# A change to a kernel

A Trainium2 kernel in Tile. Each change is traced through the code before it is run; then its result is given, and at the end why.

## The inputs

From the reference program:

~~~python
D_MODEL = 1024
BATCH = 1
SEQ = 512
DEPTH = 2
CHUNK = 64
D_A = D_MODEL // 2
S5_H = 16
S5_G = D_A // S5_H
S5_P = 64
DT_MIN = 1e-3
DT_MAX = 1e-1
D_B = D_MODEL - D_A
POOL_WINDOWS = (2, 4, 8, 16)
POOL_GROUPS = len(POOL_WINDOWS)
POOL_C = D_B // POOL_GROUPS
SB_HEADS = 16
SB_HEAD_DIM = D_MODEL // SB_HEADS
SB_BLOCK = 128
N_EXPERTS = 16
N_EXPERT_GROUPS = 4
EXPERTS_PER_GROUP = N_EXPERTS // N_EXPERT_GROUPS
TOP_K = 2
D_EXPERT = 512
PLE_DIM = 256
DEEPNORM_ALPHA = (2 * DEPTH) ** 0.25
DEEPNORM_BETA = (8 * DEPTH) ** -0.25
LN_EPS = 1e-5
N_EVEN = (DEPTH + 1) // 2
N_ODD = DEPTH // 2
kernel_name = 'hybrid_s5_pool_stickbreak_moe_trunk'
F32 = jnp.float32
~~~

The reference program's inputs, by name, type and shape:

~~~text
x: float32 [1, 512, 1024]
p: float32 [2, 1, 512, 256]
ab_w_in: float32 [1, 1024, 1024]
s5_lambda_re: float32 [1, 32, 64]
s5_lambda_im: float32 [1, 32, 64]
s5_log_dt: float32 [1, 32]
s5_b_re: float32 [1, 32, 64, 16]
s5_b_im: float32 [1, 32, 64, 16]
s5_c_re: float32 [1, 32, 16, 64]
s5_c_im: float32 [1, 32, 16, 64]
s5_d: float32 [1, 32, 16]
s5_w_glu: float32 [1, 512, 512]
pool_w: float32 [1, 4, 128, 128]
pool_scale: float32 [1, 512]
ab_w_out: float32 [1, 1024, 1024]
sb_w_qkv: float32 [1, 1024, 3072]
sb_w_out: float32 [1, 1024, 1024]
ln_mix_g: float32 [2, 1024]
ln_mix_b: float32 [2, 1024]
ln_ffn_g: float32 [2, 1024]
ln_ffn_b: float32 [2, 1024]
router_w: float32 [1024, 16]
router_bias: float32 [16]
moe_w1: float32 [2, 16, 1024, 512]
moe_w3: float32 [2, 16, 1024, 512]
moe_w2: float32 [2, 16, 512, 1024]
ple_w_proj: float32 [2, 256, 1024]
ple_w_gate: float32 [2, 1024, 1024]
~~~

## The kernel

This version passes the check below. Parts that the changes do not touch are left out, as marked.

~~~python
import math
from contextlib import ExitStack
import concourse.bass as bass
import concourse.tile as tile
from concourse import mybir
F32 = mybir.dt.float32
F32R = mybir.dt.float32r
BF = mybir.dt.bfloat16
I32 = mybir.dt.int32
AF = mybir.ActivationFunctionType
OP = mybir.AluOpType
AX = mybir.AxisListType
D = 1024
S = 512
NT = 4
KB = 8
ALPHA = 4.0 ** 0.25
EPS = 1e-5
NE = 16
NR = 17
RING = 6
NH = 5
GATES = (-1, 6, 9, 13)
NEG = -1e30
def dram(ap, offset, dims):
    return bass.AP(tensor=ap.tensor, offset=ap.offset + offset, ap=dims)
class Trunk:
    def __init__(self, ctx, tc, I, out, dbg=None, stop=99):
        self.tc, self.nc, self.I, self.out = tc, tc.nc, I, out
        self.dbgs = dbg or {}
        self.stop = stop
        self.cp = ctx.enter_context(tc.tile_pool(name="cp", bufs=1))
        self.sb = ctx.enter_context(tc.tile_pool(name="sb", bufs=1))
        self.ps = ctx.enter_context(tc.tile_pool(name="ps", bufs=1, space=bass.MemoryType.PSUM))
        self.dp = ctx.enter_context(tc.tile_pool(name="dp", bufs=1, space=bass.MemoryType.DRAM))
        self.queue = []
        self.loaded = 0
        self.used = 0
        self.raws = {}
    def dbg(self, name, ap):
        if name in self.dbgs:
            self.nc.sync.dma_start(self.dbgs[name], ap)
    def slot(self, name, dt=F32):
        return self.sb.tile([128, 2048], dt, tag="raw", bufs=NR, name=name)
    def half4(self, name, dt=F32):
        return self.sb.tile([128, 1024], dt, tag="h", bufs=NH, name=name)
    def bank(self, tag, name):
        return self.ps.tile([128, 512], F32, tag=tag, bufs={"A": 4, "B": 2, "T": 2}[tag], name=name)
    def half(self, name, part):
        return self.slot(f"{name}{part}", F32R).rearrange("p (k t) -> p k t", k=4)
    def xt_pair(self, name):
        return [self.half(name, a) for a in ("h0", "h1", "l0", "l1")]
    def op(self, X, kb, sl=slice(None)):
        return X[kb // 4][:, kb % 4, sl], X[2 + kb // 4][:, kb % 4, sl]
    def ring_pair(self, name):
        h = self.sb.tile([128, 1024], F32R, tag="wh", bufs=RING, name=name + "h")
        l = self.sb.tile([128, 1024], F32R, tag="wl", bufs=RING, name=name + "l")
        return h, l
    def split(self, hi, lo, src):
        self.nc.scalar.activation(hi, src, AF.Copy)
        self.nc.vector.tensor_tensor(lo, src, hi.bitcast(F32), op=OP.subtract)
    def mm3(self, out, s, m, first, last):
        t = self.nc.tensor
        t.matmul(out, s[0], m[0], start=first, stop=False)
        t.matmul(out, s[0], m[1], start=False, stop=False)
        t.matmul(out, s[1], m[0], start=False, stop=last)
    def plan(self, ap, k, n):
        self.queue.append((ap, k, n))
        return len(self.queue) - 1
    def prefetch(self, upto):
        while self.loaded < min(upto, len(self.queue)):
            ap, k, n = self.queue[self.loaded]
            t = self.slot(f"raw{self.loaded}")
            self.nc.sync.dma_start(t[:, :k * n].rearrange("p (k n) -> p k n", k=k),
                                   ap.rearrange("(k p) n -> p k n", p=128))
            self.raws[self.loaded] = t
            self.loaded += 1
    def weights(self, ahead):
        i = self.used
        self.prefetch(i + 1 + ahead)
        self.used += 1
        ap, k, n = self.queue[i]
        raw = self.raws.pop(i)
        kh = min(k, 1024 // n)
        out = []
        for a in range(0, k, kh):
            h, l = self.ring_pair(f"w{i}_{a}")
            self.split(h[:, :kh * n], l[:, :kh * n], raw[:, a * n:(a + kh) * n])
            h, l = (t[:, :kh * n].rearrange("p (k n) -> p k n", k=kh) for t in (h, l))
            out += [(h[:, q, :], l[:, q, :]) for q in range(kh)]
        return out
    def consts(self):
        nc, cp = self.nc, self.cp
        jp = self.slot("jp", I32)[:, :128]
        nc.gpsimd.iota(jp, pattern=[[1, 128]], base=0, channel_multiplier=-1)
        self.ident = cp.tile([128, 128], F32, name="ident")
        nc.vector.tensor_scalar(self.ident, jp, 0.0, None, op0=OP.is_equal)
        self.jp = jp
        self.mhalf = cp.tile([128, 1], F32, name="mhalf")
        nc.vector.memset(self.mhalf, -0.5)
    def late_consts(self):
        nc, cp, jp = self.nc, self.cp, self.jp
        self.tri = cp.tile([128, 128], BF, name="tri")
        nc.vector.tensor_scalar(self.tri, jp, -0.5, None, op0=OP.is_gt)
        self.ones = cp.tile([128, 128], BF, name="ones")
        nc.vector.memset(self.ones, 1.0)
        self.slotrow = cp.tile([128, 128], BF, name="slotrow")
        nc.gpsimd.iota(self.slotrow, pattern=[[1, 128]], base=1, channel_multiplier=0,
                       allow_small_or_imprecise_dtypes=True)
        self.identb = cp.tile([128, 128], BF, name="identb")
        nc.vector.tensor_scalar(self.identb, self.ident, -30000.0, None, op0=OP.mult)
        self.padv = cp.tile([128, 1], F32, name="padv")
        nc.gpsimd.iota(self.padv, pattern=[[1, 1]], base=6000, channel_multiplier=1,
                       allow_small_or_imprecise_dtypes=True)
        self.tokv = cp.tile([128, NT, 2], F32, name="tokv")
        nc.gpsimd.iota(self.tokv, pattern=[[256, NT], [1, 2]], base=1, channel_multiplier=2,
                       allow_small_or_imprecise_dtypes=True)
        self.w16 = cp.tile([128, 16], F32, name="w16")
        nc.gpsimd.iota(self.w16, pattern=[[-1, 16]], base=16, channel_multiplier=0,
                       allow_small_or_imprecise_dtypes=True)
        self.ii = cp.tile([32, 16], F32, name="ii")
        nc.vector.tensor_tensor(self.ii, self.ident[0:32, 0:16], self.ident[0:32, 16:32], op=OP.add)
        self.rbias = cp.tile([128, 16], F32, name="rbias")
        nc.gpsimd.dma_start(self.rbias, dram(self.I["router_bias"], 0, [[0, 128], [1, 16]]))
        self.icnt = cp.tile([128, 16], F32, name="icnt")
        nc.gpsimd.iota(self.icnt, pattern=[[1, 16]], base=1, channel_multiplier=0, allow_small_or_imprecise_dtypes=True)
        nc.vector.reciprocal(self.icnt, self.icnt)
    def transposes(self, xt, i, X):
        nc = self.nc
        for hf in range(2):
            p = self.bank("T", "pT")
            for k in range(4):
                kb = hf * 4 + k
                nc.tensor.transpose(p[:, k * 128:(k + 1) * 128], xt[:, kb * 128:(kb + 1) * 128], self.ident)
            sl = (slice(None), slice(None), slice(i * 128, (i + 1) * 128))
            self.split(X[hf][sl], X[2 + hf][sl], p.rearrange("p (k t) -> p k t", k=4))
    def load_x(self, src, name):
        out = []
        for a in range(2):
            t = self.slot(f"{name}{a}").rearrange("p (i d) -> p i d", i=2)
            for i in range(2):
                r = (2 * a + i) * 128
                self.nc.sync.dma_start(t[:, i, :], src[r:r + 128, :])
                out.append(t[:, i, :])
        return out
    def cmul(self, outr, outi, ar, ai, br, bi, t1, t2, conj=False):
        v = self.nc.vector
        v.tensor_tensor(t1, ar, br, op=OP.mult)
        v.tensor_tensor(t2, ai, bi, op=OP.mult)
        v.tensor_tensor(outr, t1, t2, op=OP.add if conj else OP.subtract)
        v.tensor_tensor(t1, ai, br, op=OP.mult)
        v.tensor_tensor(t2, ar, bi, op=OP.mult)
        v.tensor_tensor(outi, t1, t2, op=OP.subtract if conj else OP.add)
    def s5_load(self):
        nc, I = self.nc, self.I
# ... lines 156 to 162 left out
        ldt = self.cp.tile([16, 2], F32, name="ldt")
# ... lines 164 to 176 left out
        self.dsk = self.cp.tile([128, 4], F32, name="dsk")
        nc.scalar.dma_start(self.dsk, dram(I["s5_d"], 0, [[1, 128], [128, 4]]))
        self.psc = self.cp.tile([128, 4], F32, name="psc")
        nc.scalar.dma_start(self.psc, dram(I["pool_scale"], 0, [[1, 128], [128, 4]]))
    def s5_prep1(self):
# ... lines 182 to 186 left out
        def col():
            n[0] += 1
            return sm[:, n[0] - 1, :]
# ... lines 190 to 192 left out
        pT = self.bank("T", "pT")
# ... lines 194 to 216 left out
        L = sml[:, 1024:1312].rearrange("p (a l g) -> p a l g", a=2, l=9)
# ... lines 218 to 279 left out
        pt = self.slot("s5P").rearrange("p (a g c) -> p a g c", a=2, g=16)
# ... lines 281 to 296 left out
    def s5_prep3(self):
# ... lines 298 to 303 left out
        CT = self.bsl[:, 1024:1536].rearrange("p (a g h) -> p a g h", a=2, g=16)
# ... lines 305 to 307 left out
        M = [self.slot(f"s5M{a}").rearrange("p (g l h) -> p g l h", g=16, l=8) for a in range(2)]
# ... lines 309 to 319 left out
    def s5_prep4(self):
        nc, v = self.nc, self.nc.vector
        self.T = [self.slot(f"s5T{a}").rearrange("p (g x) -> p g x", g=16) for a in range(2)]
# ... lines 323 to 325 left out
        kd = self.dp.tile([16, 4096], F32, name="kd")
# ... lines 327 to 345 left out
    def mixer0(self):
        nc, I = self.nc, self.I
        v = nc.vector
        self.prefetch(1)
        xt = self.load_x(I["x"][0], "x0_")
# ... lines 351 to 358 left out
        U = self.slot("U").rearrange("p (g c) -> p g c", g=32)
        ud = self.dp.tile([512, 512], F32, name="ud")
        def win_block(w, o):
            p = self.bank("A", "pA")
            for kb in range(KB):
                s = tuple(t[:, o * 128:(o + 1) * 128] for t in w[kb])
                self.mm3(p, s, self.op(xp, kb), kb == 0, kb == KB - 1)
            return p
# ... lines 367 to 385 left out
        P = self.P
# ... lines 387 to 442 left out
        Y = self.slot("Ysb").rearrange("p (q j g h) -> p q j g h", q=2, j=8, g=8)
# ... lines 444 to 497 left out
        self.xt = self.load_x(I["x"][0], "x0r_")
        self.out_proj(cat, 0, (1, 0))
    def proj_x(self, ps, i, X, ws, order=range(KB)):
        ts = slice(i * 128, (i + 1) * 128)
        order = list(order)
        for kb in order:
            self.mm3(ps, self.op(X, kb, ts), ws[kb], kb == order[0], kb == order[-1])
    def mixer1(self):
        nc, v = self.nc, self.nc.vector
        gp = nc.gpsimd
        X = self.xt_pair("x2T")
# ... lines 509 to 511 left out
        st = [{}, {}]
        def vproj(hh):
            w = self.weights(1) + self.weights(1)
            vs = self.slot(f"v{hh}").rearrange("p (i d) -> p i d", i=NT)
            for i in range(NT):
                p = self.bank("A", "pA")
                self.proj_x(p, i, X, w)
                nc.scalar.activation(vs[:, i], p, AF.Copy)
            return vs
        def qkv():
            w = self.weights(1)
            Q = self.half("Q", "S")
# ... lines 524 to 533 left out
            H, L = self.half("K", "H"), self.half("K", "L")
# ... lines 535 to 547 left out
        def attend(hh, pg, vs, qk):
            Q, H, L = qk
# ... lines 550 to 596 left out
    def out_proj(self, cat, layer, khs):
        nc, v = self.nc, self.nc.vector
        xt = self.xt
        self.ln_setup("ln_mix", layer)
        self.st = st = self.cp.tile([128, NT, 12], F32, tag="st", bufs=2, name=f"st{layer}m")
        self.load_p(layer)
        self.split_p(layer)
        def finish(nh, i, ps):
            h = slice(nh * 512, (nh + 1) * 512)
            v.scalar_tensor_tensor(xt[i][:, h], xt[i][:, h], ALPHA, ps, op0=OP.mult, op1=OP.add)
            v.bn_stats(st[:, i, nh * 6:(nh + 1) * 6], xt[i][:, h])
        ps = [self.bank("A", "pA") for _ in range(NT)]
        for n, kh in enumerate(khs):
# ... lines 610 to 616 left out
        ws = {}
        for kh in khs:
            for k, w in enumerate(self.weights(4)):
                ws[kh * 4 + k] = w
        for i in range(NT):
            p = self.bank("A", "pA")
            self.proj_x(p, i, cat, ws, [kh * 4 + k for kh in khs for k in range(4)])
            finish(1, i, p)
            self.ln_finish(xt[i], st[:, i], f"{layer}m{i}")
    def load_p(self, layer):
        t = self.slot(f"pn{layer}")
        self.pn = t[:, :1024].rearrange("p (i d) -> p i d", i=NT)
        self.rraw = t[:, 1024:1024 + KB * 16].rearrange("p (k e) -> p k e", k=KB)
        self.nc.scalar.dma_start(self.rraw, self.I["router_w"].rearrange("(k p) e -> p k e", p=128))
        self.nc.scalar.dma_start(self.pn, self.I["p"][layer, 0].rearrange("(i p) d -> p i d", p=128))
    def split_p(self, layer):
        pT = self.slot(f"pT{layer}", F32R).rearrange("p (a k t) -> p a k t", a=2, k=2)
        for k in range(2):
            p = self.bank("T", "pT")
            for i in range(NT):
                self.nc.tensor.transpose(p[:, i * 128:(i + 1) * 128], self.pn[:, i, k * 128:(k + 1) * 128], self.ident)
            self.split(pT[:, 0, k, :], pT[:, 1, k, :], p)
        self.pT = pT
        self.rwa = self.half4("rwa", F32R)[:, :KB * 32].rearrange("p (k a e) -> p k a e", k=KB, a=2)
        self.split(self.rwa[:, :, 0, :], self.rwa[:, :, 1, :], self.rraw)
    def ln_setup(self, nm, layer):
        t = self.slot(f"{nm}{layer}").rearrange("p (a d) -> p a d", a=2)
        for a, s in enumerate("gb"):
            self.nc.gpsimd.dma_start(t[:, a, :], dram(self.I[f"{nm}_{s}"], layer * D, [[0, 128], [1, D]]))
        self.lng, self.lnb = t[:, 0, :], t[:, 1, :]
    def ln_finish(self, x, st, name):
        nc, v = self.nc, self.nc.vector
        mv = self.cp.tile([128, 4], F32, tag="mv", bufs=4, name="mv" + name)
        v.bn_aggr(mv[:, 0:2], st)
        v.tensor_scalar(mv[:, 2:3], mv[:, 1:2], EPS, None, op0=OP.add)
        nc.gpsimd.tensor_tensor(mv[:, 3:4], mv[:, 2:3], self.mhalf, op=OP.pow)
        v.scalar_tensor_tensor(x, x, mv[:, 0:1], self.lng, op0=OP.subtract, op1=OP.mult)
        v.scalar_tensor_tensor(x, x, mv[:, 3:4], self.lnb, op0=OP.mult, op1=OP.add)
    def route(self, X, layer):
        nc, v, cp = self.nc, self.nc.vector, self.cp
        rt = self.half4("rt")
        pr = self.bank("B", "pB")
        for kb in range(KB):
            nc.tensor.matmul(pr[:32], self.rwa[:, kb].rearrange("p a e -> p (a e)"), self.op(X, kb)[0],
                             start=(kb == 0), stop=False)
            nc.tensor.matmul(pr[:16], self.rwa[:, kb, 0], self.op(X, kb)[1],
                             start=False, stop=(kb == KB - 1))
        rs = rt[:32, 0:512]
        v.tensor_copy(rs, pr[:32])
        pl = self.bank("T", "pT")
        for i in range(NT):
            nc.tensor.matmul(pl[:, i * 16:(i + 1) * 16], rs[:, i * 128:(i + 1) * 128], self.ii, start=True, stop=True)
        off = [512]
        def f(*shape):
            n = 1
            for x in shape:
                n *= x
            o = off[0]
            off[0] += n
            names = "abc"[:len(shape)]
            ap = rt[:, o:o + n]
            if len(shape) > 1:
                pat = " ".join(names)
                ap = ap.rearrange(f"p ({pat}) -> p {pat}", **{c: x for c, x in zip(names, shape)})
            return ap
        sc, sel = f(NT, 16), f(NT, 16)
        nc.scalar.activation(sc, pl[:, :64].rearrange("p (a b) -> p a b", a=NT), AF.Sigmoid)
        v.tensor_tensor(sel, sc, self.rbias[:, None, :].to_broadcast([128, NT, 16]), op=OP.add)
        s4 = sel.rearrange("p a (g e) -> p (a g) e", g=4)
        mx, mn = f(16, 2), f(16, 2)
        v.tensor_tensor(mx, s4[:, :, 0:4:2], s4[:, :, 1:4:2], op=OP.max)
        v.tensor_tensor(mn, s4[:, :, 0:4:2], s4[:, :, 1:4:2], op=OP.min)
        t1, t2, t3 = f(NT, 4), f(NT, 4), f(NT, 4)
        fl = lambda ap: ap.rearrange("p a b -> p (a b)")
        v.tensor_tensor(fl(t1), mx[:, :, 0], mx[:, :, 1], op=OP.max)
        v.tensor_tensor(fl(t2), mx[:, :, 0], mx[:, :, 1], op=OP.min)
# ... lines 693 to 698 left out
        v.tensor_reduce(red, t1, AX.X, OP.max)
        v.tensor_tensor(t1, t1, red.to_broadcast(bc4), op=OP.is_equal)
        v.tensor_tensor(t1, t1, self.w16[:, None, 0:4].to_broadcast(bc4), op=OP.mult)
        v.tensor_reduce(red, t1, AX.X, OP.max)
        v.tensor_tensor(t1, t1, red.to_broadcast(bc4), op=OP.is_equal)
        v.tensor_scalar(t2, t1, -1.0, -NEG, op0=OP.add, op1=OP.mult)
        sm = f(NT, 16)
        ge = lambda ap: ap.rearrange("p a (g e) -> p (a g) e", g=4)
        b44 = [128, 16, 4]
        v.tensor_tensor(ge(sm), ge(sel), fl(t1)[:, :, None].to_broadcast(b44), op=OP.mult)
        v.tensor_tensor(ge(sm), ge(sm), fl(t2)[:, :, None].to_broadcast(b44), op=OP.add)
        m = f(2, NT, 16)
        e16 = f(NT, 16)
        for k in range(2):
            v.tensor_reduce(red, sm, AX.X, OP.max)
            v.tensor_tensor(e16, sm, red.to_broadcast(bc16), op=OP.is_equal)
            v.tensor_tensor(e16, e16, self.w16[:, None, :].to_broadcast(bc16), op=OP.mult)
            v.tensor_reduce(red, e16, AX.X, OP.max)
            v.tensor_tensor(m[:, k], e16, red.to_broadcast(bc16), op=OP.is_equal)
            if k == 0:
                v.scalar_tensor_tensor(sm, m[:, 0], 2 * NEG, sm, op0=OP.mult, op1=OP.add)
        mb = cp.tile([128, NT, 16], BF, tag="mb", bufs=1, name=f"mb{layer}")
        v.tensor_tensor(mb, m[:, 0], m[:, 1], op=OP.add)
        pp = self.bank("T", "pT")
        for i in range(NT):
            o = pp[:, i * 16:(i + 1) * 16]
            for q in range(i):
                nc.tensor.matmul(o, self.ones, mb[:, q, :], start=(q == 0), stop=False)
            nc.tensor.matmul(o, self.tri, mb[:, i, :], start=(i == 0), stop=True)
        for q in range(NT):
            nc.tensor.matmul(pp[:, 64:80], self.ones, mb[:, q, :], start=(q == 0), stop=(q == NT - 1))
        v.tensor_reduce(red[:, 0], pp[:, 64:80], AX.X, OP.max)
        self.flag = cp.tile([128, 1], I32, tag="flag", bufs=2, name=f"flag{layer}")
        v.tensor_scalar(self.flag, red[:, 0], 128.5, None, op0=OP.is_gt)
        keep = cp.tile([128, 2, NT, 17], F32, tag="keep", bufs=1, name=f"keep{layer}")
        pos = keep[:, :, :, 16:17]
        self.gates = gt = cp.tile([128, 3, NT, 1], F32, tag="gates", bufs=2, name=f"gates{layer}")
        for k in range(2):
            v.tensor_tensor(e16, m[:, k], pp[:, :64].rearrange("p (a b) -> p a b", a=NT), op=OP.mult)
            v.tensor_reduce(pos[:, k], e16, AX.X, OP.add)
        self.pos = pos
        self.val = val = keep[:, :, :, :16]
        for k in range(2):
            v.tensor_tensor(val[:, k], m[:, k], self.tokv[:, :, k:k + 1].to_broadcast(bc16), op=OP.mult)
        self.ix, self.iy = self.lists(0, f"{layer}")
        for k in range(2):
            v.tensor_tensor(e16, m[:, k], sc, op=OP.mult)
            v.tensor_reduce(gt[:, k], e16, AX.X, OP.add)
        v.tensor_tensor(gt[:, 2], gt[:, 0], gt[:, 1], op=OP.add)
        v.reciprocal(gt[:, 2], gt[:, 2])
        for k in range(2):
            v.tensor_tensor(gt[:, k], gt[:, k], gt[:, 2], op=OP.mult)
    def lists(self, base, name, oh=None, pl=None):
        nc, v, cp = self.nc, self.nc.vector, self.cp
        pos = self.pos
        if base:
            pos = cp.tile([128, 2, NT, 1], F32, tag="pos", bufs=1, name="pos" + name)
            v.tensor_scalar(pos, self.pos, -float(base), None, op0=OP.add)
        oh = (self.half4("oh") if oh is None else oh).rearrange("p (x s) -> p x s", x=8)
        pl = self.bank("T", "pT") if pl is None else pl
        for k in range(2):
            for i in range(NT):
                x = k * NT + i
                v.tensor_scalar(oh[:, x], self.slotrow, pos[:, k, i], None, op0=OP.is_equal)
                nc.tensor.matmul(pl[:, :16], oh[:, x], self.val[:, k, i], start=(x == 0), stop=(x == 2 * NT - 1))
        ix = cp.tile([128, 16], I32, tag="ix", bufs=2, name="ix" + name)
        iy = cp.tile([128, 16], I32, tag="iy", bufs=2, name="iy" + name)
        pf = cp.tile([128, 16], F32, tag="pf", bufs=1, name="pf" + name)
        v.tensor_scalar(pf, pl[:, :16], 0.5, self.padv, op0=OP.is_lt, op1=OP.mult)
        v.scalar_tensor_tensor(iy, pl[:, :16], -1.0, pf, op0=OP.add, op1=OP.add)
        v.tensor_scalar(ix, iy, 1, None, op0=OP.logical_shift_right)
        return ix, iy
    def ffn(self, layer, last):
        nc, v = self.nc, self.nc.vector
        xt = self.xt
        X = self.xt_pair(f"x{layer}T")
        xd = self.dp.tile([S, D], F32, name=f"xd{layer}")
        yd = self.dp.tile([2 * S, D], F32, name=f"yd{layer}")
        pT = self.pT
        xgs = self.slot(f"xg{layer}").rearrange("p (a d) -> p a d", a=2)
        nc.gpsimd.memset(xgs, 0.0)
        for i in range(NT):
            nc.gpsimd.dma_start(xd[i * 128:(i + 1) * 128, :], xt[i])
            self.transposes(xt[i], i, X)
        self.prefetch(self.used + 2 * GATES.count(-1) + 7)
        self.route(X, layer)
        def gather(e):
            nc.gpsimd.indirect_dma_start(
                out=xgs[:, e % 2, :], out_offset=None, in_=xd[:, :],
                in_offset=bass.IndirectOffsetOnAxis(ap=self.ix[:, e:e + 1], axis=0),
                bounds_check=S - 1, oob_is_err=False)
        gather(0)
        gather(1)
        def ple(p, i, w):
            ts = slice(i * 128, (i + 1) * 128)
            for k in range(2):
                self.mm3(p, (pT[:, 0, k, ts], pT[:, 1, k, ts]), w[k], k == 0, k == 1)
        LA = 6
        def gate(c):
            w = self.weights(LA)
            wp = self.weights(LA)
            cs = slice(c * 256, (c + 1) * 256)
            for b in range(2):
                p = self.bank("A" if c < ng else "B", "pG").rearrange("p (i n) -> p i n", i=2)
                for i in range(2):
                    self.proj_x(p[:, i], 2 * b + i, X, w)
                sg = self.half4("sg")[:, :512].rearrange("p (i n) -> p i n", i=2)
                nc.scalar.activation(sg, p, AF.Sigmoid)
                p = self.bank("B", "pB").rearrange("p (i n) -> p i n", i=2)
                for i in range(2):
                    ple(p[:, i], 2 * b + i, wp)
                v.tensor_tensor(sg, sg, p, op=OP.mult)
                for i in range(2):
                    x = xt[2 * b + i][:, cs]
                    v.scalar_tensor_tensor(x, x, ALPHA, sg[:, i], op0=OP.mult, op1=OP.add)
        ng = GATES.count(-1)
        for c in range(ng):
            gate(c)
        def load_g(e):
            g = self.slot(f"g{layer}_{e}", F32R).rearrange("p (a k t) -> p a k t", a=2, k=KB)
            for hf in range(2):
                p = self.bank("T", "pT")
                for k in range(4):
                    kb = hf * 4 + k
                    nc.tensor.transpose(p[:, k * 128:(k + 1) * 128], xgs[:, e % 2, kb * 128:(kb + 1) * 128], self.ident)
                ks = slice(hf * 4, hf * 4 + 4)
                self.split(g[:, 0, ks], g[:, 1, ks], p.rearrange("p (k t) -> p k t", k=4))
            if e + 2 < NE:
                gather(e + 2)
            return g
        def up(g, hh, kh):
            for a in range(2):
                w = self.weights(LA)
                for k in range(4):
                    kb = kh * 4 + k
                    self.mm3(hh[a], (g[:, 0, kb], g[:, 1, kb]), w[k], kb == 0, kb == KB - 1)
        def act(hh):
            sg = self.half4("sg")[:, :512]
            nc.scalar.activation(sg, hh[0], AF.Silu)
            v.tensor_tensor(sg, sg, hh[1], op=OP.mult)
            return sg
        def down(e, sg):
            sT = self.half4("sT", F32R).rearrange("p (a k t) -> p a k t", a=2, k=4)
            p = self.bank("T", "pT")
            for k in range(4):
                nc.tensor.transpose(p[:, k * 128:(k + 1) * 128], sg[:, k * 128:(k + 1) * 128], self.ident)
            self.split(sT[:, 0], sT[:, 1], p.rearrange("p (k t) -> p k t", k=4))
            ysb = self.half4("ysb")
            for nh in range(2):
                w = self.weights(LA)
                py = self.bank("B", "pB")
                for k in range(4):
                    self.mm3(py, (sT[:, 0, k], sT[:, 1, k]), w[k], k == 0, k == 3)
                nc.scalar.activation(ysb[:, nh * 512:(nh + 1) * 512], py, AF.Copy)
            nc.gpsimd.indirect_dma_start(
                out=yd[:, :], out_offset=bass.IndirectOffsetOnAxis(ap=self.iy[:, e:e + 1], axis=0),
                in_=ysb, in_offset=None, bounds_check=2 * S - 1, oob_is_err=False)
        g = load_g(0)
        hh = [self.bank("A", "pA"), self.bank("A", "pA")]
        up(g, hh, 0)
        gn = load_g(1)
        up(g, hh, 1)
        for e in range(NE):
            LA = 6 if e <= GATES[-1] else 10
            sg = act(hh)
            if e + 1 < NE:
                hn = [self.bank("A", "pA"), self.bank("A", "pA")]
                up(gn, hn, 0)
                hh = hn
            down(e, sg)
            if e in GATES:
                gate(GATES.index(e))
            if e + 1 < NE:
                g = gn
                if e + 2 < NE:
                    gn = load_g(e + 2)
                up(g, hh, 1)
        self.overflow(layer, xd, yd)
        self.ln_setup("ln_ffn", layer)
        st = self.cp.tile([128, NT, 12], F32, tag="st", bufs=2, name=f"st{layer}f")
        for i in range(NT):
            yt = self.slot(f"yt{layer}")
            nc.gpsimd.dma_start(yt, yd[i * 256:(i + 1) * 256, :].rearrange("(p a) d -> p (a d)", a=2))
            for k in range(2):
                v.scalar_tensor_tensor(xt[i], yt[:, k * D:(k + 1) * D], self.gates[:, k, i], xt[i],
                                       op0=OP.mult, op1=OP.add)
            for nh in range(2):
                v.bn_stats(st[:, i, nh * 6:(nh + 1) * 6], xt[i][:, nh * 512:(nh + 1) * 512])
            self.ln_finish(xt[i], st[:, i], f"{layer}f{i}")
            if last:
                nc.gpsimd.dma_start(self.out[i * 128:(i + 1) * 128, :], xt[i])
    def overflow(self, layer, xd, yd):
        nc, v, I = self.nc, self.nc.vector, self.I
        rv = nc.values_load(self.flag[0:1, 0:1], min_val=0, max_val=1,
                            skip_runtime_bounds_check_because="a comparison gives 0 or 1")
        with self.tc.If(rv > 0):
            xs = self.slot("xs").rearrange("p (k t) -> p k t", k=16)
            xo = self.slot("xo")
            xo, yo = xo[:, :D], xo[:, D:]
            wb = [self.slot(f"wo{a}") for a in range(2)]
            so = self.half4("so")[:, :512]
            id2 = self.sb.tile([128, 2], I32, tag="id2", bufs=1, name="id2")
            hh = [self.bank("A", "pA"), self.bank("A", "pA")]
            pt = self.bank("T", "pT")
            py = self.bank("B", "pB")
            nc.gpsimd.memset(xo, 0.0)
            for kk in range(1, NT):
                ix, iy = self.lists(kk * 128, f"o{layer}_{kk}", wb[0][:, :1024], pt)
                ld = self.dp.tile([128, 32], I32, name=f"ld{layer}_{kk}")
                nc.gpsimd.dma_start(ld[:, :16], ix)
                nc.gpsimd.dma_start(ld[:, 16:], iy)
                with self.tc.For_i(0, NE) as e:
                    for a in range(2):
                        nc.gpsimd.dma_start(id2[:, a:a + 1], ld[:, bass.ds(e + 16 * a, 1)])
                    nc.gpsimd.indirect_dma_start(
                        out=xo, out_offset=None, in_=xd[:, :],
                        in_offset=bass.IndirectOffsetOnAxis(ap=id2[:, 0:1], axis=0),
                        bounds_check=S - 1, oob_is_err=False)
                    for hf in range(2):
                        for k in range(4):
                            kb = hf * 4 + k
                            nc.tensor.transpose(pt[:, k * 128:(k + 1) * 128], xo[:, kb * 128:(kb + 1) * 128], self.ident)
                        v.tensor_copy(xs[:, hf * 4:hf * 4 + 4, :], pt.rearrange("p (k t) -> p k t", k=4))
                    for a, nm in enumerate(("moe_w1", "moe_w3")):
                        for kh in range(2):
                            w = wb[kh].rearrange("p (k n) -> p k n", k=4)
                            nc.sync.dma_start(w, I[nm][layer, bass.ds(e, 1), kh * 512:(kh + 1) * 512, :].rearrange(
                                "o (k p) n -> p (o k) n", p=128))
                            for k in range(4):
                                kb = kh * 4 + k
                                nc.tensor.matmul(hh[a], xs[:, kb, :], w[:, k, :], start=(kb == 0), stop=(kb == KB - 1))
                    nc.scalar.activation(so, hh[0], AF.Sigmoid)
                    v.tensor_tensor(so, so, hh[0], op=OP.mult)
                    v.tensor_tensor(so, so, hh[1], op=OP.mult)
                    for k in range(4):
                        nc.tensor.transpose(pt[:, k * 128:(k + 1) * 128], so[:, k * 128:(k + 1) * 128], self.ident)
                    v.tensor_copy(xs[:, 8:12, :], pt.rearrange("p (k t) -> p k t", k=4))
                    for nh in range(2):
                        w = wb[nh].rearrange("p (k n) -> p k n", k=4)
                        nc.sync.dma_start(w, I["moe_w2"][layer, bass.ds(e, 1), :, nh * 512:(nh + 1) * 512].rearrange(
                            "o (k p) n -> p (o k) n", p=128))
                        for k in range(4):
                            nc.tensor.matmul(py, xs[:, 8 + k, :], w[:, k, :], start=(k == 0), stop=(k == 3))
                        v.tensor_copy(yo[:, nh * 512:(nh + 1) * 512], py)
                    nc.gpsimd.indirect_dma_start(
                        out=yd[:, :], out_offset=bass.IndirectOffsetOnAxis(ap=id2[:, 1:2], axis=0),
                        in_=yo, in_offset=None, bounds_check=2 * S - 1, oob_is_err=False)
    def plan_mixer0(self):
        I = self.I
        win = I["ab_w_in"][0]
        for c in range(4):
            self.plan(win[:, c * 256:(c + 1) * 256], 8, 256)
        self.plan(I["s5_w_glu"][0], 4, 512)
        self.plan(I["pool_w"][0].rearrange("g c d -> (g c) d"), 4, 128)
        self.plan_out(I["ab_w_out"][0], (1, 0))
    def plan_out(self, wo, khs):
        for nh in range(2):
            for kh in khs:
                self.plan(wo[kh * 512:(kh + 1) * 512, nh * 512:(nh + 1) * 512], 4, 512)
    def plan_mixer1(self):
        wq = self.I["sb_w_qkv"][0]
        def v(hh):
            for kh in range(2):
                self.plan(wq[kh * 512:(kh + 1) * 512, 2048 + hh * 512:2048 + (hh + 1) * 512], 4, 512)
        def qk(hh, pg):
            for a in range(2):
                c = a * 1024 + hh * 512 + pg * 256
                self.plan(wq[:, c:c + 256], 8, 256)
        v(0)
# ... lines 968 to 973 left out
    def plan_ffn(self, layer):
        I = self.I
        wg = I["ple_w_gate"][layer]
        wp = I["ple_w_proj"][layer]
        def gate(c):
            self.plan(wg[:, c * 256:(c + 1) * 256], 8, 256)
            self.plan(wp[:, c * 256:(c + 1) * 256], 2, 256)
        def up(e, kh):
            for n in ("moe_w1", "moe_w3"):
                self.plan(I[n][layer, e, kh * 512:(kh + 1) * 512, :], 4, 512)
        for c in range(GATES.count(-1)):
            gate(c)
        up(0, 0)
        up(0, 1)
        for e in range(NE):
            if e + 1 < NE:
                up(e + 1, 0)
            for nh in range(2):
                self.plan(I["moe_w2"][layer, e, :, nh * 512:(nh + 1) * 512], 4, 512)
            if e in GATES:
                gate(GATES.index(e))
            if e + 1 < NE:
                up(e + 1, 1)
    def build(self):
        nc = self.nc
        self.consts()
        if self.stop == 10:
            self.plan_ffn(0)
            self.late_consts()
            self.xt = self.load_x(self.I["x"][0], "xq")
            self.load_p(0)
            self.split_p(0)
            self.ffn(0, True)
            return
        if self.stop == 20:
            self.plan_mixer1()
            self.late_consts()
            self.xt = self.load_x(self.I["x"][0], "xq")
            self.mixer1()
            for i in range(NT):
                nc.sync.dma_start(self.out[i * 128:(i + 1) * 128, :], self.xt[i])
            return
        self.plan_mixer0()
        if self.stop > 30:
# ... lines 1018 to 1021 left out
        if "x1" in self.dbgs:
            for i in range(NT):
                nc.sync.dma_start(self.dbgs["x1"][i * 128:(i + 1) * 128, :], self.xt[i])
            return
        self.ffn(0, False)
        self.mixer1()
        self.ffn(1, True)
def trunk(tc, I, out, dbg=None, stop=99):
    with ExitStack() as ctx:
        Trunk(ctx, tc, I, out, dbg, stop).build()
_INS = ['x', 'p', 'ab_w_in', 's5_lambda_re', 's5_lambda_im', 's5_log_dt', 's5_b_re', 's5_b_im', 's5_c_re', 's5_c_im',
        's5_d', 's5_w_glu', 'pool_w', 'pool_scale', 'ab_w_out', 'sb_w_qkv', 'sb_w_out', 'ln_mix_g', 'ln_mix_b',
        'ln_ffn_g', 'ln_ffn_b', 'router_w', 'router_bias', 'moe_w1', 'moe_w3', 'moe_w2', 'ple_w_proj', 'ple_w_gate']
def kernel(**inputs):
    import numpy as _np
    import concourse.bacc as _bacc
    from concourse.bass_utils import run_bass_kernel_spmd as _run
    nc = _bacc.Bacc("TRN2", target_bir_lowering=False, num_devices=1)
    arrays, aps = {}, {}
    for name in _INS:
        a = _np.ascontiguousarray(inputs[name])
        arrays[f"in_{name}_dram"] = a
        aps[name] = nc.dram_tensor(f"in_{name}_dram", a.shape, mybir.dt.from_np(a.dtype), kind="ExternalInput").ap()
    out = nc.dram_tensor("out_0_dram", (1, S, D), F32, kind="ExternalOutput").ap()
    with tile.TileContext(nc) as tc:
        trunk(tc, aps, out[0])
    r = _run(nc, [arrays], core_ids=[0])
    return r.results[0]["out_0_dram"]
~~~

## The check

Each version is built for the chip and then run in the instruction-level simulator with its race detector on. The run must end, and the outputs must be finite and agree with the reference within bounds. A version can fail by a data race, a semaphore race, a deadlock, NaN or inf, wrong values, a read of memory that it has not written, or a refusal by the build. The simulator fills memory that was never written with NaN and refuses most reads of bytes that still belong to an earlier tile. Tile gives a tile its slot at its first write; tiles of one tag take their slots in the order in which the code first writes them, while other ready work may be reordered; a deadlock over slots is found when the kernel is built.

## Change 1, to the kernel above

~~~diff
--- before.py
+++ after.py
@@ -20,7 +20,8 @@
 NR = 17
 RING = 6
 NH = 5
-GATES = (-1, 6, 9, 13)
+GATES = (-1, 5, 9, 14)
+OVER = 11
 NEG = -1e30
 def dram(ap, offset, dims):
     return bass.AP(tensor=ap.tensor, offset=ap.offset + offset, ap=dims)
@@ -740,7 +741,9 @@
         self.val = val = keep[:, :, :, :16]
         for k in range(2):
             v.tensor_tensor(val[:, k], m[:, k], self.tokv[:, :, k:k + 1].to_broadcast(bc16), op=OP.mult)
-        self.ix, self.iy = self.lists(0, f"{layer}")
+        tiles = self.list_tiles("m")
+        self.ix, self.iy = tiles[:2]
+        self.lists(0, tiles)
         for k in range(2):
             v.tensor_tensor(e16, m[:, k], sc, op=OP.mult)
             v.tensor_reduce(gt[:, k], e16, AX.X, OP.add)
@@ -748,11 +751,16 @@
         v.reciprocal(gt[:, 2], gt[:, 2])
         for k in range(2):
             v.tensor_tensor(gt[:, k], gt[:, k], gt[:, 2], op=OP.mult)
-    def lists(self, base, name, oh=None, pl=None):
-        nc, v, cp = self.nc, self.nc.vector, self.cp
+    def list_tiles(self, tag):
+        t = self.cp.tile([128, 32], I32, tag="ix" + tag, bufs=1, name="ix" + tag)
+        pf = self.cp.tile([128, 16], F32, tag="pf" + tag, bufs=1, name="pf" + tag)
+        return t[:, :16], t[:, 16:], pf
+    def lists(self, base, tiles, oh=None, pl=None):
+        nc, v = self.nc, self.nc.vector
         pos = self.pos
+        ix, iy, pf = tiles
         if base:
-            pos = cp.tile([128, 2, NT, 1], F32, tag="pos", bufs=1, name="pos" + name)
+            pos = pf[:, 8:].rearrange("p (k i o) -> p k i o", k=2, o=1)
             v.tensor_scalar(pos, self.pos, -float(base), None, op0=OP.add)
         oh = (self.half4("oh") if oh is None else oh).rearrange("p (x s) -> p x s", x=8)
         pl = self.bank("T", "pT") if pl is None else pl
@@ -761,13 +769,9 @@
                 x = k * NT + i
                 v.tensor_scalar(oh[:, x], self.slotrow, pos[:, k, i], None, op0=OP.is_equal)
                 nc.tensor.matmul(pl[:, :16], oh[:, x], self.val[:, k, i], start=(x == 0), stop=(x == 2 * NT - 1))
-        ix = cp.tile([128, 16], I32, tag="ix", bufs=2, name="ix" + name)
-        iy = cp.tile([128, 16], I32, tag="iy", bufs=2, name="iy" + name)
-        pf = cp.tile([128, 16], F32, tag="pf", bufs=1, name="pf" + name)
         v.tensor_scalar(pf, pl[:, :16], 0.5, self.padv, op0=OP.is_lt, op1=OP.mult)
         v.scalar_tensor_tensor(iy, pl[:, :16], -1.0, pf, op0=OP.add, op1=OP.add)
         v.tensor_scalar(ix, iy, 1, None, op0=OP.logical_shift_right)
-        return ix, iy
     def ffn(self, layer, last):
         nc, v = self.nc, self.nc.vector
         xt = self.xt
@@ -787,7 +791,12 @@
                 out=xgs[:, e % 2, :], out_offset=None, in_=xd[:, :],
                 in_offset=bass.IndirectOffsetOnAxis(ap=self.ix[:, e:e + 1], axis=0),
                 bounds_check=S - 1, oob_is_err=False)
+        def scatter(e, src):
+            nc.gpsimd.indirect_dma_start(
+                out=yd[:, :], out_offset=bass.IndirectOffsetOnAxis(ap=self.iy[:, e:e + 1], axis=0),
+                in_=src, in_offset=None, bounds_check=2 * S - 1, oob_is_err=False)
         gather(0)
+        scatter(NE - 1, xgs[:, 1, :])
         gather(1)
         def ple(p, i, w):
             ts = slice(i * 128, (i + 1) * 128)
@@ -837,76 +846,105 @@
             nc.scalar.activation(sg, hh[0], AF.Silu)
             v.tensor_tensor(sg, sg, hh[1], op=OP.mult)
             return sg
-        def down(e, sg):
+        def down(sg):
             sT = self.half4("sT", F32R).rearrange("p (a k t) -> p a k t", a=2, k=4)
             p = self.bank("T", "pT")
             for k in range(4):
                 nc.tensor.transpose(p[:, k * 128:(k + 1) * 128], sg[:, k * 128:(k + 1) * 128], self.ident)
             self.split(sT[:, 0], sT[:, 1], p.rearrange("p (k t) -> p k t", k=4))
-            ysb = self.half4("ysb")
             for nh in range(2):
                 w = self.weights(LA)
                 py = self.bank("B", "pB")
                 for k in range(4):
                     self.mm3(py, (sT[:, 0, k], sT[:, 1, k]), w[k], k == 0, k == 3)
-                nc.scalar.activation(ysb[:, nh * 512:(nh + 1) * 512], py, AF.Copy)
-            nc.gpsimd.indirect_dma_start(
-                out=yd[:, :], out_offset=bass.IndirectOffsetOnAxis(ap=self.iy[:, e:e + 1], axis=0),
-                in_=ysb, in_offset=None, bounds_check=2 * S - 1, oob_is_err=False)
+                yield slice(nh * 512, (nh + 1) * 512), py
         g = load_g(0)
         hh = [self.bank("A", "pA"), self.bank("A", "pA")]
         up(g, hh, 0)
         gn = load_g(1)
         up(g, hh, 1)
-        for e in range(NE):
-            LA = 6 if e <= GATES[-1] else 10
+        for e in range(NE - 1):
+            LA = 3 if e in (OVER - 1, OVER) else 6 if e <= GATES[-1] else 10
             sg = act(hh)
-            if e + 1 < NE:
-                hn = [self.bank("A", "pA"), self.bank("A", "pA")]
-                up(gn, hn, 0)
-                hh = hn
-            down(e, sg)
+            hh = [self.bank("A", "pA"), self.bank("A", "pA")]
+            up(gn, hh, 0)
+            ysb = self.half4("ysb")
+            for h, py in down(sg):
+                nc.scalar.activation(ysb[:, h], py, AF.Copy)
+            scatter(e, ysb)
+            if e == OVER:
+                self.overflow(layer, xd, yd)
+            if e == NE - 3:
+                oht = self.last_onehot()
+                self.ln_setup("ln_ffn", layer)
             if e in GATES:
                 gate(GATES.index(e))
-            if e + 1 < NE:
-                g = gn
-                if e + 2 < NE:
-                    gn = load_g(e + 2)
-                up(g, hh, 1)
-        self.overflow(layer, xd, yd)
-        self.ln_setup("ln_ffn", layer)
+            g = gn
+            if e + 2 < NE:
+                gn = load_g(e + 2)
+            up(g, hh, 1)
+        yts = []
+        for i in range(NT):
+            yt = self.slot(f"yt{layer}_{i}")
+            nc.sync.dma_start(yt, yd[i * 256:(i + 1) * 256, :].rearrange("(p a) d -> p (a d)", a=2))
+            yts.append(yt)
+        yl = self.slot(f"yl{layer}", F32R).rearrange("p (a d) -> p a d", a=2)
+        for h, py in down(act(hh)):
+            self.split(yl[:, 0, h], yl[:, 1, h], py)
+        for i in range(NT):
+            for k in range(2):
+                v.scalar_tensor_tensor(xt[i], yts[i][:, k * D:(k + 1) * D], self.gates[:, k, i], xt[i],
+                                       op0=OP.mult, op1=OP.add)
         st = self.cp.tile([128, NT, 12], F32, tag="st", bufs=2, name=f"st{layer}f")
         for i in range(NT):
-            yt = self.slot(f"yt{layer}")
-            nc.gpsimd.dma_start(yt, yd[i * 256:(i + 1) * 256, :].rearrange("(p a) d -> p (a d)", a=2))
-            for k in range(2):
-                v.scalar_tensor_tensor(xt[i], yt[:, k * D:(k + 1) * D], self.gates[:, k, i], xt[i],
-                                       op0=OP.mult, op1=OP.add)
             for nh in range(2):
-                v.bn_stats(st[:, i, nh * 6:(nh + 1) * 6], xt[i][:, nh * 512:(nh + 1) * 512])
+                h = slice(nh * 512, (nh + 1) * 512)
+                p = self.bank("A", "pA")
+                for a in range(2):
+                    nc.tensor.matmul(p, oht[:, i * 128:(i + 1) * 128], yl[:, a, h], start=(a == 0), stop=(a == 1))
+                v.scalar_tensor_tensor(xt[i][:, h], p, self.gl[:, i], xt[i][:, h], op0=OP.mult, op1=OP.add)
+                v.bn_stats(st[:, i, nh * 6:(nh + 1) * 6], xt[i][:, h])
             self.ln_finish(xt[i], st[:, i], f"{layer}f{i}")
             if last:
-                nc.gpsimd.dma_start(self.out[i * 128:(i + 1) * 128, :], xt[i])
+                nc.sync.dma_start(self.out[i * 128:(i + 1) * 128, :], xt[i])
+    def last_onehot(self):
+        nc, v = self.nc, self.nc.vector
+        sel = self.cp.tile([128, 3, NT, 1], F32, tag="sel", bufs=1, name="sel")
+        v.tensor_scalar(sel[:, 0:2], self.val[:, :, :, NE - 1:NE], 0.5, None, op0=OP.is_gt)
+        oh = self.half4("ohl").rearrange("p (x s) -> p x s", x=8)
+        p = self.bank("T", "pT")
+        for i in range(NT):
+            for k in range(2):
+                o = oh[:, 2 * i + k]
+                v.tensor_scalar(o, self.slotrow, self.pos[:, k, i], sel[:, k, i], op0=OP.is_equal, op1=OP.mult)
+                nc.tensor.matmul(p[:, i * 128:(i + 1) * 128], o, self.ident, start=(k == 0), stop=(k == 1))
+        oht = self.slot("oht", F32R)[:, :512]
+        nc.scalar.activation(oht, p, AF.Copy)
+        self.gl = gl = self.cp.tile([128, NT, 1], F32, tag="gl", bufs=1, name="gl")
+        v.tensor_tensor(sel[:, 0:2], sel[:, 0:2], self.gates[:, 0:2], op=OP.mult)
+        v.tensor_tensor(gl, sel[:, 0], sel[:, 1], op=OP.add)
+        return oht
     def overflow(self, layer, xd, yd):
         nc, v, I = self.nc, self.nc.vector, self.I
         rv = nc.values_load(self.flag[0:1, 0:1], min_val=0, max_val=1,
                             skip_runtime_bounds_check_because="a comparison gives 0 or 1")
         with self.tc.If(rv > 0):
-            xs = self.slot("xs").rearrange("p (k t) -> p k t", k=16)
+            xs = self.slot("xs")
+            xs, so = xs[:, :1536].rearrange("p (k t) -> p k t", k=12), xs[:, 1536:]
             xo = self.slot("xo")
             xo, yo = xo[:, :D], xo[:, D:]
-            wb = [self.slot(f"wo{a}") for a in range(2)]
-            so = self.half4("so")[:, :512]
+            wb = self.slot("wo")
+            tiles = self.list_tiles("o")
             id2 = self.sb.tile([128, 2], I32, tag="id2", bufs=1, name="id2")
             hh = [self.bank("A", "pA"), self.bank("A", "pA")]
             pt = self.bank("T", "pT")
             py = self.bank("B", "pB")
             nc.gpsimd.memset(xo, 0.0)
             for kk in range(1, NT):
-                ix, iy = self.lists(kk * 128, f"o{layer}_{kk}", wb[0][:, :1024], pt)
+                self.lists(kk * 128, tiles, wb[:, :1024], pt)
                 ld = self.dp.tile([128, 32], I32, name=f"ld{layer}_{kk}")
-                nc.gpsimd.dma_start(ld[:, :16], ix)
-                nc.gpsimd.dma_start(ld[:, 16:], iy)
+                nc.gpsimd.dma_start(ld[:, :16], tiles[0])
+                nc.gpsimd.dma_start(ld[:, 16:], tiles[1])
                 with self.tc.For_i(0, NE) as e:
                     for a in range(2):
                         nc.gpsimd.dma_start(id2[:, a:a + 1], ld[:, bass.ds(e + 16 * a, 1)])
@@ -921,7 +959,7 @@
                         v.tensor_copy(xs[:, hf * 4:hf * 4 + 4, :], pt.rearrange("p (k t) -> p k t", k=4))
                     for a, nm in enumerate(("moe_w1", "moe_w3")):
                         for kh in range(2):
-                            w = wb[kh].rearrange("p (k n) -> p k n", k=4)
+                            w = wb.rearrange("p (k n) -> p k n", k=4)
                             nc.sync.dma_start(w, I[nm][layer, bass.ds(e, 1), kh * 512:(kh + 1) * 512, :].rearrange(
                                 "o (k p) n -> p (o k) n", p=128))
                             for k in range(4):
@@ -934,7 +972,7 @@
                         nc.tensor.transpose(pt[:, k * 128:(k + 1) * 128], so[:, k * 128:(k + 1) * 128], self.ident)
                     v.tensor_copy(xs[:, 8:12, :], pt.rearrange("p (k t) -> p k t", k=4))
                     for nh in range(2):
-                        w = wb[nh].rearrange("p (k n) -> p k n", k=4)
+                        w = wb.rearrange("p (k n) -> p k n", k=4)
                         nc.sync.dma_start(w, I["moe_w2"][layer, bass.ds(e, 1), :, nh * 512:(nh + 1) * 512].rearrange(
                             "o (k p) n -> p (o k) n", p=128))
                         for k in range(4):
~~~

### Trace

1. The diff, in order.
 - `GATES` becomes (-1, 5, 9, 14), with `OVER = 11`.
 - `route` uses `list_tiles("m")`; `lists` takes tiles, and `pos` moves into `pf[:, 8:]`. Tags ixm/pfm/ixo/pfo replace ix, iy, pf, pos.
 - `scatter` is factored out, and a scatter of `xgs[:, 1]` for expert 15 is added before `gather(1)`.
 - `down` becomes a generator; the loop covers experts 0..14, with `LA` 3 at e=10 and 11.
 - `overflow` moves to e=11; `last_onehot` and `ln_setup` move to e=13.
 - The tail loads four `yts` on sync, splits expert 15 into `yl`, and adds it by matmul with `oht`.
 - `last_onehot` adds sel, ohl, oht, gl. `overflow` uses three raw slots, with `so` inside `xs` and a single `wb`.

2. Weight order. The plan at e issues up(e+1,0), two w2 parts, a gate if `e in GATES`, then up(e+1,1). The loop at e=0, 5 and 14 does the same. At e=14 the gate is index 3, then up(15,1); the tail `down` takes the last two w2 parts. `down(act(hh))` runs `act` first, and the generator takes weights only inside its loop. The sequences agree.

3. Lists. `pf[:, 8:]` has 8 columns = 2·4·1, the shape of `self.pos`. For kk=1, 2, 3, `pos` is written, eight one-hots read it, then `v.tensor_scalar(pf, pl[:, :16], ...)` overwrites all 16 columns. Could that clobber a scalar still in use? Writer and readers touch one tile, so Tile tracks the write after the reads, and the next kk rewrites `pos` first. With base 0 the alias is not made. `iy` is written before `ix` reads it. ixm has bufs=1: layer 1 waits for layer 0's gathers and scatters, none of which needs layer 1.

4. Is every row of yd written before `yts`? Experts 0..14 scatter their main rows and overflow scatters positions past 128. Expert 15's main rows get zeros: `memset(xgs, 0.0)` precedes, `gather(0)` writes only half 0, and the scatter reads half 1 before `gather(1)` writes it. Pad indices are 6000 and above, minus 1, so the bounds check drops them. Overflow rows differ from main rows, so running it at e=11 overwrites nothing later. No NaN row remains.

5. Expert 15 contribution. `o` is [token, slot]: (slotrow == pos)·sel. `matmul(p[:, i*128:...], o, self.ident)` gives [slot, token]. Each pair starts with k=0 and ends with k=1 before the next column block starts, so a start clearing the bank's written-bits harms no finished block. `oht` of 0/1 is exact in F32R; `yl` hi plus lo restores y. A token past position 128 has an all-zero column and takes its yd row, while main tokens have zero there. `gl` is the sum of sel·gate over k; sel has its 0:2 part written first. The value is right. In the final `scalar_tensor_tensor`, p is the only PSUM input and `gl[:, i]` is [128,1]: legal. `split` on py likewise has one PSUM input.

6. Banks during overflow at e=11. hh for expert 12 holds two half-built A banks; expert 11's pair was read by `act`. The overflow pair makes 4 of 4, pt takes one T and py one B. The matmuls inside clear bits only in their own banks. No collision.

7. Raw slots at e=11: xt 2, X 4, xgs 1, pT 1, gn 1 = 9. After the last w2 with LA 3, three raws are ahead: 12. Overflow adds 3: 15 of 17. `xs` uses 12·128 = 1536 columns and `so` the other 512. The single `wb` is reloaded only after its matmuls, by tracked dependencies.

8. Raw slots at e=13: 9 fixed plus 6 ahead = 15, oht 16, ln 17. Then `gn = load_g(15)` needs an 18th. Is this a cycle? The oldest raws belong to up(14,1), coded after `load_g(15)`. Their split writes wh/wl, not tag raw, so tag order does not hold it back. The ring frees from w2(13)'s matmuls, which use raws already loaded and banks B. up(14,1) needs g14, already present, and hh, already held. So the split may run first, free a raw slot, and g15 takes it. Other ready work may be reordered.

9. Next at e=14: fixed xt 2, X 4, xgs, pT, g15, oht, ln = 11, leaving 6 for raws against 7 wanted with LA 6. The seventh prefetch waits for the current split, which needs no later raw. While g14 also lives there are 5. Each stall ends with a split of an earlier-loaded raw. After the gate, X and pT go; the tail holds xt 2, oht, ln, yts 4, yl and at most 7 raws = 16. No cycle is visible, but step 8 is tight.

10. SBUF. Raw 17·8192 = 139264, h 5·4096 = 20480, rings 12·4096 = 49152: 208896. Printed small tiles, rounded to 32 bytes, come to about 3744 before, with ix/iy/pf/pos at 352. Now ixm 128 + pfm 64 + ixo 128 + pfo 64 = 384, sel 64, gl 32: growth 128, total about 212768 against about 212,800. It fits among printed tiles; `attend` and other hidden lines are partly left out and could hold more.

11. Moved pieces. `ln_setup` at e=13 replaces `self.lng`, and no `ln_finish` runs until the tail. The gate at e=14 scales xt before the yts additions in code order, all through tracked xt. `yts` on sync read yd after Pool scatters; the Trainium skill's page on DMA requires a wait on the completion semaphore, and Tile emits it from the tracked access to yd. The h tiles: sg, sT, ysb, ohl with 5 slots, each released by work that needs no later h tile.

12. Weighing: no wrong value, stale read or unordered access was found. The riskiest new access is g15's slot at e=13, closed by `self.split(h[:, :kh * n], l[:, :kh * n], raw[...])`, which can run ahead of it and release a raw. Next are SBUF, with about 60 bytes to spare, and the tight tail. The forecast is a pass, with a slot deadlock as the main alternative.

Verdict before the run: it passes the check (chance of passing: 70 in 100).

### Result

The version passed the check.

## Why change 1 passed

A near version deadlocked:

~~~text
DeadlockException: Deadlock detected!
Tile iyo0_1_4290 (needed by I-4261, BassTileConditionalBlock from kernel.py::928) is waiting for a slot of tag 'iy' of pool 'cp' (bufs=2); only 1 of that tag's slots is held (by iy0_1678), but this control-flow block can't start until as many are free as its body uses.
If the tiles on a line above must be live at the same time, raise bufs= for their tag or give some of them another tag.
  line 1080, in kernel: with tile.TileContext(nc) as tc:
~~~

From that version to this one:

~~~diff
--- before.py
+++ after.py
@@ -742,5 +742,7 @@
         for k in range(2):
             v.tensor_tensor(val[:, k], m[:, k], self.tokv[:, :, k:k + 1].to_broadcast(bc16), op=OP.mult)
-        self.ix, self.iy = self.lists(0, f"{layer}")
+        tiles = self.list_tiles("m")
+        self.ix, self.iy = tiles[:2]
+        self.lists(0, tiles)
         for k in range(2):
             v.tensor_tensor(e16, m[:, k], sc, op=OP.mult)
@@ -750,9 +752,14 @@
         for k in range(2):
             v.tensor_tensor(gt[:, k], gt[:, k], gt[:, 2], op=OP.mult)
-    def lists(self, base, name, oh=None, pl=None):
-        nc, v, cp = self.nc, self.nc.vector, self.cp
+    def list_tiles(self, tag):
+        t = self.cp.tile([128, 32], I32, tag="ix" + tag, bufs=1, name="ix" + tag)
+        pf = self.cp.tile([128, 16], F32, tag="pf" + tag, bufs=1, name="pf" + tag)
+        return t[:, :16], t[:, 16:], pf
+    def lists(self, base, tiles, oh=None, pl=None):
+        nc, v = self.nc, self.nc.vector
         pos = self.pos
+        ix, iy, pf = tiles
         if base:
-            pos = cp.tile([128, 2, NT, 1], F32, tag="pos", bufs=1, name="pos" + name)
+            pos = pf[:, 8:].rearrange("p (k i o) -> p k i o", k=2, o=1)
             v.tensor_scalar(pos, self.pos, -float(base), None, op0=OP.add)
         oh = (self.half4("oh") if oh is None else oh).rearrange("p (x s) -> p x s", x=8)
@@ -763,11 +770,7 @@
                 v.tensor_scalar(oh[:, x], self.slotrow, pos[:, k, i], None, op0=OP.is_equal)
                 nc.tensor.matmul(pl[:, :16], oh[:, x], self.val[:, k, i], start=(x == 0), stop=(x == 2 * NT - 1))
-        ix = cp.tile([128, 16], I32, tag="ix", bufs=2, name="ix" + name)
-        iy = cp.tile([128, 16], I32, tag="iy", bufs=2, name="iy" + name)
-        pf = cp.tile([128, 16], F32, tag="pf", bufs=1, name="pf" + name)
         v.tensor_scalar(pf, pl[:, :16], 0.5, self.padv, op0=OP.is_lt, op1=OP.mult)
         v.scalar_tensor_tensor(iy, pl[:, :16], -1.0, pf, op0=OP.add, op1=OP.add)
         v.tensor_scalar(ix, iy, 1, None, op0=OP.logical_shift_right)
-        return ix, iy
     def ffn(self, layer, last):
         nc, v = self.nc, self.nc.vector
@@ -932,4 +935,5 @@
             xo, yo = xo[:, :D], xo[:, D:]
             wb = self.slot("wo")
+            tiles = self.list_tiles("o")
             id2 = self.sb.tile([128, 2], I32, tag="id2", bufs=1, name="id2")
             hh = [self.bank("A", "pA"), self.bank("A", "pA")]
@@ -938,8 +942,8 @@
             nc.gpsimd.memset(xo, 0.0)
             for kk in range(1, NT):
-                ix, iy = self.lists(kk * 128, f"o{layer}_{kk}", wb[:, :1024], pt)
+                self.lists(kk * 128, tiles, wb[:, :1024], pt)
                 ld = self.dp.tile([128, 32], I32, name=f"ld{layer}_{kk}")
-                nc.gpsimd.dma_start(ld[:, :16], ix)
-                nc.gpsimd.dma_start(ld[:, 16:], iy)
+                nc.gpsimd.dma_start(ld[:, :16], tiles[0])
+                nc.gpsimd.dma_start(ld[:, 16:], tiles[1])
                 with self.tc.For_i(0, NE) as e:
                     for a in range(2):
~~~

The riskiest point is `if e == OVER: self.overflow(layer, xd, yd)`, because the block now runs while the main lists are in use. After it come the scatters for experts 12, 13 and 14, which read `self.iy`, and the gather for expert 15, which reads `self.ix`.

The deciding rule comes from the message: here the control-flow block cannot start until as many slots of tag `iy` are free as its body uses. In the near version the main `iy` and those of `kk` 1, 2 and 3 shared tag `iy` with bufs=2. `iy0_1678` held one slot, and its release needed scatters coded after the block. One of the two slots was free and the block still could not start, so its body needed both, and the block waited on work that sits behind it.

Here `tiles = self.list_tiles("o")` takes tags `ixo` and `pfo`, one tile each outside the `kk` loop. The main lists sit in `ixm` and `pfm`, so they hold nothing that the block needs. The three trips reuse the pair in turn, ordered by tracked dependencies. In the kernel before the change the shared tag was harmless, since `overflow` followed every expert's scatter.

The block's other demands also fit: three raw slots beside 12 held, and two A banks beside expert 12's pair.

On a chip. No chip run of this version is shown, and a pass in the simulator leaves that open.

The trace in hindsight. The forecast was right, but the trace passed over the deciding point. Step 1 listed the tags "ixm/pfm/ixo/pfo", and step 3 tested `ixm` only between layers. Steps 6 and 7 counted banks and raw slots for the block but never its list tags.

Step 9 is false at "xt 2, X 4, xgs, pT, g15, oht, ln = 11, leaving 6": the last reader of `xgs` is `load_g(15)`, coded at e=13, so the fixed count becomes 10, leaving 7.

Step 8 rested on a guess that the splits run ahead of `g15`; the build settles that no slot cycle arises there. Step 10's doubt about left-out tiles is settled too: the build found space.

To carry over. When a conditional block moves ahead of later uses of tiles that share a tag with its body, count for each such tag the slots held across the block against those its body needs. Separate tags, with the block's tiles taken once outside its loop, keep the two apart.
